# A change to a kernel

A Trainium2 kernel in Tile. Each change is traced through the code before it is run; then its result is given, and at the end why.

## The inputs

From the reference program:

~~~python
D_MODEL = 1024
BATCH = 1
SEQ = 512
DEPTH = 1
HEAD_DIM = 64
ATTN_HEADS = 8
DILATION_GROUPS = ((128, 1), (512, 4), (2048, 16))
N_GROUPS = len(DILATION_GROUPS)
ATTN_WIDTH = ATTN_HEADS * HEAD_DIM
QKV_WIDTH = N_GROUPS * ATTN_WIDTH
BLOCK = 128
ROPE_THETA = 10000.0
NEG_INF = -1e30
SSM_GROUP = 16
SSM_GROUPS = 32
SSM_WIDTH = SSM_GROUP * SSM_GROUPS
SSM_STATE = 64
DT_MIN = 1e-3
DT_MAX = 1e-1
N_BRANCH = 2
IN_WIDTH = 3 * QKV_WIDTH + SSM_WIDTH + N_BRANCH * D_MODEL
D_FF = -(-(8 * D_MODEL) // (3 * 256)) * 256
DN_ALPHA = (2.0 * DEPTH) ** 0.25
DN_BETA = (8.0 * DEPTH) ** -0.25
LN_EPS = 1e-5
kernel_name = "dilated_attn_s5_gated_hybrid_deepnorm"
~~~

The reference program's inputs, by name, type and shape:

~~~text
x: float32 [1, 512, 1024]
w_in: float32 [1, 1024, 7168]
b_gate: float32 [1, 2, 1024]
w_attn_br: float32 [1, 512, 1024]
w_ssm_br: float32 [1, 512, 1024]
w_out: float32 [1, 1024, 1024]
ssm_a_re: float32 [1, 32, 64]
ssm_a_im: float32 [1, 32, 64]
ssm_log_dt: float32 [1, 32]
ssm_b_re: float32 [1, 32, 64, 16]
ssm_b_im: float32 [1, 32, 64, 16]
ssm_c_re: float32 [1, 32, 16, 64]
ssm_c_im: float32 [1, 32, 16, 64]
ssm_d: float32 [1, 512]
w_glu: float32 [1, 512, 1024]
ln1_g: float32 [1, 1024]
ln1_b: float32 [1, 1024]
w_ff_gate: float32 [1, 1024, 2816]
w_ff_up: float32 [1, 1024, 2816]
w_ff_down: float32 [1, 2816, 1024]
ln2_g: float32 [1, 1024]
ln2_b: float32 [1, 1024]
~~~

## The kernel

This version passes the check below. Parts that the changes do not touch are left out, as marked.

~~~python
import math
from collections import deque
from contextlib import ExitStack
import numpy as np
import concourse.bass as bass
import concourse.tile as tile
from concourse import mybir
F32 = mybir.dt.float32
F32R = mybir.dt.float32r
I32 = mybir.dt.int32
AF = mybir.ActivationFunctionType
ALU = mybir.AluOpType
P = 128
S = 512
D = 1024
KT = D // P
NTT = S // P
DFF = 2816
NFF = DFF // P
NH = 8
NPAIR = 4
NG = 32
NGP = 16
ALPHA = 2.0 ** 0.25
EPS = 1e-5
RND = 12582912.0
NEG = -1e30
STEPS = [("u", 0, un, c) for un in range(2) for c in range(2)]
for _g in range(3):
    for _which, _un in ((("v", 0), ("v", 1), ("k", 0), ("k", 1), ("q", 0), ("q", 1)) if _g == 0 else
                        (("k", 0), ("v", 0), ("q", 0), ("k", 1), ("v", 1), ("q", 1))):
        STEPS += [(_which, _g, _un, _c) for _c in range(2)]
STEPS += [("g", 0, un, c) for un in range(8) for c in range(2)]
N_GLU = len(STEPS)
N_BR = N_GLU + 4
N_OUT = N_BR + 8
N_FF = N_OUT + 8
N_DOWN = N_FF + 2 * NFF
NLAST = 4
A0, A1 = 17, 35
class Later:
    def __init__(self, eng):
        self.eng, self.ops = eng, deque()
    def __getattr__(self, name):
        fn = getattr(self.eng, name)
        return lambda *a, **k: self.ops.append((fn, a, k))
    def take(self, n):
        while n > 0 and self.ops:
            fn, a, k = self.ops.popleft()
            fn(*a, **k)
            n -= 1
    def take_from(self, other, n):
        for _ in range(n):
            self.ops.append(other.ops.popleft())
    def interleave(self, *others):
        sizes = [len(o.ops) for o in others]
        while any(o.ops for o in others):
            o = max(((len(o.ops) / max(s, 1), -j) for j, (o, s) in enumerate(zip(others, sizes))))
            self.ops.append(others[-o[1]].ops.popleft())
class Weights:
    def __init__(self, nc, pool, split):
        self.nc, self.split_to = nc, split
        self.units, self.raw, self.views = [], {}, {}
        self.free = deque((pool, n) for n in range(3))
        self.held = deque()
        self.pool = pool
        self.n_dma = self.n_split = 0
    def add(self, src, k, slot=None):
        self.units.append((src, k, slot))
    def load(self):
        m = self.n_dma
        if m == len(self.units):
            return
        self.n_dma += 1
        self.raw[m] = self.pool.tile([P, 2048], F32, tag="wraw", name=f"raw{m}", bufs=2)
        self.nc.sync.dma_start(self.raw[m], self.units[m][0])
    def take_slot(self, n):
        pool, j = self.free.popleft()
        self.held.append((pool, j))
        hi = pool.tile([P, 1024], F32R, tag=f"whi{j}", name=f"whi{j}_{n}", bufs=1)
        lo = pool.tile([P, 1024], F32R, tag=f"wlo{j}", name=f"wlo{j}_{n}", bufs=1)
        return hi, lo
    def put(self, n, hi, lo):
        k = self.units[n // 2][1]
        self.views[n] = tuple(z.rearrange("p (k c) -> p k c", k=k) for z in (hi, lo))
    def split(self):
        n = self.n_split
        if n == 2 * len(self.units):
            return
        self.n_split += 1
        m, u = divmod(n, 2)
        slot = self.units[m][2]
        if slot is None:
            hi, lo = self.take_slot(n)
        else:
            z = slot(f"w{n}", F32R)
            hi, lo = z[:, 0:1024], z[:, 1024:2048]
        self.split_to(hi, lo, self.raw[m][:, 1024 * u : 1024 * (u + 1)])
        self.put(n, hi, lo)
        if u == 1:
            del self.raw[m]
            self.load()
    def release(self):
        self.free.append(self.held.popleft())
        self.split()
def emit(ctx, tc, i, out):
    nc = tc.nc
    pe, dve, act, pool, sp = nc.tensor, nc.vector, nc.scalar, nc.gpsimd, nc.sync
    cp = ctx.enter_context(tc.tile_pool(name="cp", bufs=1))
    wp = ctx.enter_context(tc.tile_pool(name="wp", bufs=1))
    ap_ = ctx.enter_context(tc.tile_pool(name="ap_", bufs=4))
    ps = ctx.enter_context(tc.tile_pool(name="ps", bufs=1, space=bass.MemoryType.PSUM))
    dr = ctx.enter_context(tc.tile_pool(name="dr", bufs=1, space=bass.MemoryType.DRAM))
    def bank(n, name):
        return ps.tile([P, 512], F32, tag=f"b{n}", name=name)
    def ring(*ns):
        state = [0]
        def nxt(name):
            state[0] += 1
            return bank(ns[(state[0] - 1) % len(ns)], name)
        return nxt
    dense, scores, turned, outs = ring(0, 1, 2), ring(3, 4), ring(5, 6), ring(7)
    def split(hi, lo, src, scale=None):
        if scale is None:
            act.copy(hi, src)
            dve.tensor_tensor(lo, src, hi.bitcast(F32), op=ALU.subtract)
        else:
            act.mul(hi, src, scale)
            dve.scalar_tensor_tensor(lo, src, scale, hi.bitcast(F32), op0=ALU.mult, op1=ALU.subtract)
    def mm3(dst, a, b, first, last):
        pe.matmul(dst, a[0], b[0], start=first, stop=False)
        pe.matmul(dst, a[0], b[1], start=False, stop=False)
        pe.matmul(dst, a[1], b[0], start=False, stop=last)
    def act_pair(name):
        hi = [ap_.tile([P, 4, 512], F32R, tag="act", name=f"{name}_hi{j}") for j in range(2)]
        lo = [ap_.tile([P, 4, 512], F32R, tag="act", name=f"{name}_lo{j}") for j in range(2)]
        return hi, lo
    def kslice(pair, k, cols=slice(None)):
        return pair[0][k // 4][:, k % 4, cols], pair[1][k // 4][:, k % 4, cols]
    pa_ctx = ExitStack()
    pa = pa_ctx.enter_context(tc.tile_pool(name="pa", bufs=1))
    at = pa_ctx.enter_context(tc.tile_pool(name="at", bufs=2))
    def big(n, name, dt=F32):
        return pa.tile([P, 2048], dt, tag=f"big{n}", name=name)
    def gat(n, name, dt=F32):
        return pa.tile([P, 2048], dt, tag=f"gat{n}", name=name)
    w = Weights(nc, wp, split)
    w.add(None, 8)
    for n in range(2, N_GLU, 2):
        kind, g, un, _ = STEPS[n]
        if kind == "u":
            w.add(i["w_in"][1], 8)
        elif kind == "g":
            w.add(i["w_in"][20 + un], 8)
        else:
            w.add(i["w_in"][2 + 6 * g + 2 * "kqv".index(kind) + un], 4 if kind == "v" else 8)
    for un in range(2):
        w.add(i["w_glu"][un], 4)
# ... lines 159 to 168 left out
    warm = at.tile([P, 512], F32, tag="tv", name="warm")
    pool.memset(warm, 0.0)
    wb_ = dense("warm_b")
    wact = at.tile([P, 1], F32, tag="wact", name="wact", bufs=1)
    act.activation(wact, warm[:, 0:1], AF.Exp)
    for _ in range(3):
        pe.matmul(wb_, warm[:, 0:P], warm, start=True, stop=True)
    ident = cp.tile([P, P], F32, name="ident")
    xr = [big(4 + j, f"x_raw{j}") for j in range(2)]
    xp = act_pair("x")
    small = pa.tile([P, 3, NGP], F32, name="small")
    wu0 = big(0, "wu0_raw").rearrange("p (e k c) -> p e k c", e=2, k=8)
    wu0_src = i["w_in"][0].rearrange("p (e k c) -> p e k c", e=2, k=8)
    sp.dma_start(xr[0][:, 0:1024], i["xT"][:, 0:1024])
    act.dma_start(wu0[:, :, 0:4], wu0_src[:, :, 0:4])
    sp.dma_start(small, i["ssm_small"])
    sp.dma_start(xr[0][:, 1024:2048], i["xT"][:, 1024:2048])
    act.dma_start(wu0[:, :, 4:8], wu0_src[:, :, 4:8])
    sp.dma_start(xr[1][:, 0:1024], i["xT"][:, 2048:3072])
    sp.dma_start(xr[1][:, 1024:2048], i["xT"][:, 3072:4096])
    w.n_dma = 1
    w.n_split = 2
    w.load()
    rope = pa.tile([P, 2, 512], F32, name="rope")
    masks = pa.tile([P, 2, 256], F32, name="masks")
    bgate = pa.tile([P, 16], F32, name="bgate")
# ... lines 195 to 197 left out
    dmat = pa.tile([P, 8, 16], F32, name="dmat")
    sp.dma_start(sm, i["ssm_bc"])
    w.load()
    sp.dma_start(dmat, i["dmat"])
    sp.dma_start(bgate, i["bgate"])
    sp.dma_start(ident, i["ident"])
    sp.dma_start(rope, i["rope"])
    sp.dma_start(masks, i["masks"])
    late = Later(dve)
    t16s = big(8, "t16s").rearrange("p (n g) -> p n g", g=NGP)
    n16 = iter(range(128))
    def t16():
        return t16s[:, next(n16), :]
    def ts(o, a, s1, op0, s2=None, op1=None, eng=dve):
        if s2 is None:
            eng.tensor_scalar(o, a, s1, None, op0=op0)
        else:
            eng.tensor_scalar(o, a, s1, s2, op0=op0, op1=op1)
    def stt(o, a, s1, b, op0, op1, eng=dve):
        eng.scalar_tensor_tensor(o, a, s1, b, op0=op0, op1=op1)
    def tt(o, a, b, op, eng=dve):
        eng.tensor_tensor(o, a, b, op=op)
    def nearest(o, a, scale, eng):
        ts(o, a, scale, ALU.mult, eng=eng)
        ts(o, o, RND, ALU.add, eng=eng)
        ts(o, o, RND, ALU.subtract, eng=eng)
    def exp16(o, a, eng):
        w0, w1, w2, w3, w4, w5 = (t16() for _ in range(6))
        wi = t16().bitcast(I32)
        wj = t16().bitcast(I32)
        ts(w0, a, -160.0, ALU.max, 140.0, ALU.min, eng=eng)
        nearest(w1, w0, 1.4426950408889634, eng)
        stt(w2, w1, -0.693359375, w0, ALU.mult, ALU.add, eng=eng)
        ts(w4, w1, 0.5, ALU.mult, eng=eng)
        stt(w2, w1, 2.12194440e-4, w2, ALU.mult, ALU.add, eng=eng)
        ts(w4, w4, RND, ALU.add, eng=eng)
        ts(w3, w2, 1.9875691500e-4, ALU.mult, eng=eng)
        ts(w4, w4, RND, ALU.subtract, eng=eng)
        stt(w3, w3, 1.3981999507e-3, w2, ALU.add, ALU.mult, eng=eng)
        tt(w5, w1, w4, ALU.subtract, eng=eng)
        stt(w3, w3, 8.3334519073e-3, w2, ALU.add, ALU.mult, eng=eng)
        ts(wi, w4, 127.0, ALU.add, 8388608.0, ALU.mult, eng=eng)
        stt(w3, w3, 4.1665795894e-2, w2, ALU.add, ALU.mult, eng=eng)
        ts(wj, w5, 127.0, ALU.add, 8388608.0, ALU.mult, eng=eng)
        stt(w3, w3, 1.6666665459e-1, w2, ALU.add, ALU.mult, eng=eng)
        stt(w3, w3, 5.0000001201e-1, w2, ALU.add, ALU.mult, eng=eng)
        tt(w3, w3, w2, ALU.mult, eng=eng)
        stt(w3, w3, 1.0, w2, ALU.add, ALU.add, eng=eng)
        tt(w3, w3, wi.bitcast(F32), ALU.mult, eng=eng)
        tt(o, w3, wj.bitcast(F32), ALU.mult, eng=eng)
    def sincos16(a, parts):
# ... lines 249 to 255 left out
        tt(y2, y, y, ALU.mult, eng=r0)
        ts(s, y2, -1.9515295891e-4, ALU.mult, eng=r0)
        ts(c, y2, 2.443315711809948e-5, ALU.mult, eng=r0)
        stt(s, s, 8.3321608736e-3, y2, ALU.add, ALU.mult, eng=r0)
        stt(c, c, -1.388731625493765e-3, y2, ALU.add, ALU.mult, eng=r0)
        stt(s, s, -1.6666654611e-1, y2, ALU.add, ALU.mult, eng=r0)
        stt(c, c, 4.166664568298827e-2, y2, ALU.add, ALU.mult, eng=r0)
        tt(s, s, y, ALU.mult, eng=r0)
        stt(c, c, -0.5, y2, ALU.add, ALU.mult, eng=r0)
        tt(s, s, y, ALU.add, eng=r0)
        ts(c, c, 1.0, ALU.add, eng=r0)
        for _ in range(3):
            r1.ops.append(r0.ops.popleft())
        ts(q1, n, -0.5, ALU.add, eng=r1)
        nearest(q1, q1, 0.5, r1)
        stt(q2, q1, -2.0, n, ALU.mult, ALU.add, eng=r1)
        ts(q0, q1, -0.5, ALU.add, eng=r1)
        nearest(q0, q0, 0.5, r1)
        stt(q1, q0, -2.0, q1, ALU.mult, ALU.add, eng=r1)
        ts(q0, q2, -1.0, ALU.mult, 1.0, ALU.add, eng=r1)
        ts(q1, q1, -2.0, ALU.mult, 1.0, ALU.add, eng=r1)
        late.take_from(r1, 3)
        late.interleave(r0, r1, *parts)
        so, co = t16(), t16()
        tt(so, q0, s, ALU.mult, eng=late)
        tt(co, q0, c, ALU.mult, eng=late)
        tt(p0, q2, c, ALU.mult, eng=late)
        tt(p1, q2, s, ALU.mult, eng=late)
        tt(so, so, p0, ALU.add, eng=late)
        tt(co, co, p1, ALU.subtract, eng=late)
        tt(so, so, q1, ALU.mult, eng=late)
        tt(co, co, q1, ALU.mult, eng=late)
        return so, co
    def cmul(eng, dst_r, dst_i, ar, ai, br, bi, t0, t1):
        eng.tensor_tensor(dst_r, ar, br, op=ALU.mult)
        eng.tensor_tensor(t0, ai, bi, op=ALU.mult)
        eng.tensor_tensor(dst_i, ar, bi, op=ALU.mult)
        eng.tensor_tensor(t1, ai, br, op=ALU.mult)
        eng.tensor_tensor(dst_r, dst_r, t0, op=ALU.subtract)
        eng.tensor_tensor(dst_i, dst_i, t1, op=ALU.add)
    def bc(a, n):
        return a.unsqueeze(2).broadcast_to([P, NGP, n])
    ptmp = pa.tile([P, 2, NGP, 4], F32, name="ptmp")
    def powers(t, eng):
        for n0 in (1, 2, 4):
            lim = min(t.shape[3], 2 * n0 + 1)
            s, m = slice(n0 + 1, lim), lim - n0 - 1
            cmul(eng, t[:, 0, :, s], t[:, 1, :, s], t[:, 0, :, 1 : m + 1], t[:, 1, :, 1 : m + 1],
                 bc(t[:, 0, :, n0], m), bc(t[:, 1, :, n0], m), ptmp[:, 0, :, :m], ptmp[:, 1, :, :m])
    are, aim, ldt = (small[:, j, :] for j in range(3))
    dtt, er, cr, ci, den, w0, w1, w2, w3, w4 = (t16() for _ in range(10))
    pw = pa.tile([P, 2, NGP, 9], F32, name="pw")
    a8 = pa.tile([P, 2, NGP, 8], F32, name="a8")
    a64 = pa.tile([P, 2, NGP], F32, name="a64")
    neg = pa.tile([P, 2, NGP], F32, name="neg")
    pwn = pa.tile([P, NGP, 8], F32, name="pwn")
    a8n, a64n = neg[:, 0], neg[:, 1]
    ar1, ai1 = pw[:, 0, :, 1], pw[:, 1, :, 1]
    la, lb = Later(dve), Later(dve)
    exp16(dtt, ldt, la)
    tt(den, are, are, ALU.mult, eng=lb)
    tt(w0, aim, aim, ALU.mult, eng=lb)
    for z in (pw, a8):
        lb.memset(z[:, 0, :, 0], 1.0)
        lb.memset(z[:, 1, :, 0], 0.0)
    tt(den, den, w0, ALU.add, eng=lb)
    lb.reciprocal(den, den)
    late.interleave(la, lb)
    tt(er, are, dtt, ALU.mult, eng=late)
    tt(dtt, aim, dtt, ALU.mult, eng=late)
    exp16(er, er, la)
    so, co = sincos16(dtt, [la])
    tt(ar1, er, co, ALU.mult, eng=late)
    tt(ai1, er, so, ALU.mult, eng=late)
    ts(w1, ar1, -1.0, ALU.add, eng=la)
    tt(w2, ai1, aim, ALU.mult, eng=la)
    tt(ci, ai1, are, ALU.mult, eng=la)
    tt(cr, w1, are, ALU.mult, eng=la)
    tt(w3, w1, aim, ALU.mult, eng=la)
    tt(cr, cr, w2, ALU.add, eng=la)
    tt(ci, ci, w3, ALU.subtract, eng=la)
    tt(cr, cr, den, ALU.mult, eng=la)
    tt(ci, ci, den, ALU.mult, eng=la)
    powers(pw, lb)
    bb = pa.tile([P, 2, NGP, 16], F32, name="bb")
    btmp = [zt[:, 256 * j : 256 * (j + 1)].rearrange("p (g h) -> p g h", g=NGP) for j in range(2)]
    b_raw = sm[:, 0].rearrange("p r (g h) -> p r g h", h=16)
    c_raw = sm[:, 1].rearrange("p r (g h) -> p r g h", h=16)
    cmul(la, bb[:, 0], bb[:, 1], bc(cr, 16), bc(ci, 16), b_raw[:, 0], b_raw[:, 1], *btmp)
    late.interleave(la, lb)
    ts(pwn, pw[:, 1, :, 0:8], -1.0, ALU.mult, eng=late)
    n_powers = len(late.ops)
    def step_powers():
        ts(bgate, bgate, 0.5, ALU.mult, eng=late)
        late.tensor_copy(a8[:, :, :, 1], pw[:, :, :, 8])
        powers(a8, late)
        cmul(late, a64[:, 0], a64[:, 1], a8[:, 0, :, 7], a8[:, 1, :, 7], a8[:, 0, :, 1], a8[:, 1, :, 1],
             ptmp[:, 0, :, 0], ptmp[:, 1, :, 0])
        ts(a8n, a8[:, 1, :, 1], -1.0, ALU.mult, eng=late)
        ts(a64n, a64[:, 1], -1.0, ALU.mult, eng=late)
    w.put(0, *w.take_slot(0))
    w.put(1, *w.take_slot(1))
    for q in range(4):
        for k in (2 * q, 2 * q + 1):
            split(xp[0][k // 4][:, k % 4, :], xp[1][k // 4][:, k % 4, :], xr[k // 4][:, 512 * (k % 4) : 512 * (k % 4) + 512])
            if q < 2:
                e, ks = k % 2, slice(4 * q, 4 * q + 4)
                split(w.views[e][0][:, ks], w.views[e][1][:, ks], wu0[:, e, ks])
            late.take(3)
    zds = [at.tile([P, 512], F32, tag="tv", name=f"zd{j}") for j in range(2)]
    def outer(eng, dst, a, b, bn, gh):
        nq = 1 if eng is pool else 2
        n = 8 // nq
        for q in range(nq):
            gs = slice(8 * gh + n * q, 8 * gh + n * (q + 1))
            ds = slice(n * q, n * (q + 1))
            sh = [P, n, 8, 16]
            z = (zt if nq == 1 else zds[q]).rearrange("p (g j h) -> p g j h", g=n, j=8)
            ar, ai = (a[:, r, gs].unsqueeze(2).broadcast_to(sh) for r in range(2))
            br, bi = (b[:, r, gs, 0:8].unsqueeze(3).broadcast_to(sh) for r in range(2))
            dre, dim = dst[:, ds, 0], dst[:, ds, 1]
            eng.tensor_tensor(dre, ar, br, op=ALU.mult)
            eng.tensor_tensor(z, ai, bi, op=ALU.mult)
            eng.tensor_tensor(dre, dre, z, op=ALU.subtract)
            if bn is not None:
                bm = bn[:, gs, 0:8].unsqueeze(3).broadcast_to(sh)
                eng.tensor_tensor(dim, ar, bm, op=ALU.mult)
            else:
                eng.tensor_tensor(dim, ar, bi, op=ALU.mult)
            eng.tensor_tensor(z, ai, br, op=ALU.mult)
            eng.tensor_tensor(dim, dim, z, op=ALU.add if bn is None else ALU.subtract)
    def by_group(t):
        return t.rearrange("p (g r j h) -> p g r j h", g=8, r=2, j=8)
    zss = [by_group(gat(1 + gh, f"zs{gh}")) for gh in range(2)]
    cat = [by_group(gat(3, "ca0")), by_group(big(6, "ca1"))]
    pmT = [None, None]
    ca = [None, None]
    bb2 = prep[:, 0:512].rearrange("p (a g h) -> p a g h", a=2, h=16)
    def pool_half():
        outer(pool, zss[0], bb, pw[:, :, :, 1:9], None, 0)
        outer(pool, cat[0], c_raw, pw, pwn, 0)
    def turn_b():
        for r in range(2):
            for par in range(2):
                sp.dma_start(bb2[64 * r : 64 * r + 64, par], bb[64 * par : 64 * par + 64, r])
    def turn_c(gh):
        ca[gh] = gat(1 + gh, f"cas{gh}").rearrange("p (a g e) -> p a g e", a=2, g=8)
        tf = cat[gh].rearrange("p g r j h -> p r g (j h)")
        for r in range(2):
            for par in range(2):
                sp.dma_start(ca[gh][64 * r : 64 * r + 64, par], tf[64 * par : 64 * par + 64, r])
    def make_pm(gh):
        pmT[gh] = big((0, 7)[gh], f"pmT{gh}").rearrange("p (g r m) -> p g r m", g=8, r=2)
        zf = zss[gh].rearrange("p g r j h -> p (g r) (j h)")
        pf = pmT[gh].rearrange("p g r m -> p (g r m)")
        for q in range(4):
            b = scores(f"pt{gh}{q}")
            for e in range(4):
                pe.transpose(b[:, 128 * e : 128 * e + 128], zf[:, 4 * q + e, :], ident)
            act.copy(pf[:, 512 * q : 512 * (q + 1)], b)
    kdr = dr.tile([NG, 16, 240], F32, name="kdr")
    tm = [None, None]
    zer = pa.tile([16, 1, 112], F32, name="zer")
    pool.memset(zer, 0.0)
    act.dma_start(kdr.rearrange("g h e -> h g e")[:, :, 0:112], zer.broadcast_to([16, NG, 112]))
    def make_k():
        ksb = big(1, "ksb")[:, 0:1024].rearrange("p (a e) -> p a e", a=8)
        for q2 in range(2):
# ... lines 424 to 430 left out
                              start=True, stop=True, tile_position=(0, 32 * q))
            for q in range(4):
                rows = slice(32 * q, 32 * q + 16)
                act.copy(ksb[rows, 4 * q2 : 4 * q2 + 4, :], b[rows].rearrange("p (g e) -> p g e", g=4))
        for q in range(4):
            rows = slice(32 * q, 32 * q + 16)
            dve.tensor_tensor(ksb[rows, :, 0:16], ksb[rows, :, 0:16], dmat[rows], op=ALU.add)
            sp.dma_start(kdr.rearrange("(a q) h e -> q h a e", q=4)[q][:, :, 112:240], ksb[rows])
        for j in range(2):
            tm[j] = big((6, 0)[j], f"tm{j}").rearrange("p (g m) -> p g m", g=16)
        for j in range(8):
            for h in range(2):
                sp.dma_start(tm[h][16 * (7 - j) : 16 * (7 - j) + 16],
                             kdr.rearrange("g h e -> h g e")[:, 16 * h : 16 * h + 16, 16 * (7 - j) : 16 * (7 - j) + 128])
    def proj_tile(ws, name, mid=None):
        b = dense(name)
        for k in range(KT):
            if k == 4 and mid:
                mid()
            mm3(b, (ws[0][:, k, :], ws[1][:, k, :]), kslice(xp, k), k == 0, k == KT - 1)
        return b
    udr = dr.tile([512, 512], F32, name="udr")
    ydr = dr.tile([512, 512], F32, name="ydr")
    ssm = {}
    def u_evac(b, n):
        act.copy(ssm["usb"][:, n, :].rearrange("p (j c) -> p c j", j=8), b.rearrange("p (c j) -> p c j", j=8))
    def u_first():
        ssm["usb"] = big(1, "usb").rearrange("p (q t) -> p q t", q=4)
        bs = [dense(f"pu0{e}") for e in range(2)]
        for q in range(4):
            for e in range(2):
                for k in (2 * q, 2 * q + 1):
                    mm3(bs[e], (w.views[e][0][:, k, :], w.views[e][1][:, k, :]), kslice(xp, k), k == 0, k == KT - 1)
        for e in range(2):
            u_evac(bs[e], e)
    def u_turn():
        sp.dma_start(udr.rearrange("(q p) t -> p q t", p=P), ssm["usb"])
        ssm["ut"] = big(2, "ut").rearrange("p (g c) -> p g c", g=NG)
        for j in range(8):
            sp.dma_start(ssm["ut"][16 * (7 - j) : 16 * (7 - j) + 16],
                         udr.rearrange("(g h) (j c) -> j h g c", h=16, j=8)[j])
    def state_inputs(r):
        ut = ssm["ut"]
        if r == 0:
            ssm["sst"] = big(8, "sst").rearrange("p (r g c) -> p r g c", r=2, g=NGP)
        for hf in range(2):
            b = (scores, turned)[r](f"sb{r}{hf}")
            for gp in range(8 * hf, 8 * hf + 8):
                for par in range(2):
                    pe.matmul(b[64 * par : 64 * par + 64, 64 * (gp % 8) : 64 * (gp % 8) + 64],
                              pmT[hf][:, gp % 8, r, 64 * par : 64 * par + 64], ut[:, 2 * gp + par, :],
                              start=True, stop=True)
            act.copy(ssm["sst"][:, r, 8 * hf : 8 * hf + 8, :], b.rearrange("p (g c) -> p g c", g=8))
    gx = pa.tile([P, 2, 8, NGP], F32, name="gx")
    e1 = pa.tile([P, 2, NGP], F32, name="e1")
    e2 = pa.tile([P, 2, NGP], F32, name="e2")
    def scan():
        sv = ssm["sst"].rearrange("p r g (b s) -> p r g b s", s=8)
        c1, c2 = (zt[:, 256 * j : 256 * (j + 1)].rearrange("p (r g b) -> p r g b", r=2, g=NGP) for j in range(2))
        sh4 = [P, 2, NGP, 8]
        m_r = a8[:, 0, :, 1].unsqueeze(1).unsqueeze(3).broadcast_to(sh4)
        m_i, m_n = (z.unsqueeze(2).broadcast_to(sh4[:1] + sh4[2:]) for z in (a8[:, 1, :, 1], a8n))
        for s in range(1, 8):
            last, cur = sv[:, :, :, :, s - 1], sv[:, :, :, :, s]
            pool.tensor_tensor(c1, last, m_r, op=ALU.mult)
            pool.tensor_tensor(c2[:, 0], last[:, 1], m_n, op=ALU.mult)
            pool.tensor_tensor(c2[:, 1], last[:, 0], m_i, op=ALU.mult)
            pool.tensor_tensor(cur, cur, c1, op=ALU.add)
            pool.tensor_tensor(cur, cur, c2, op=ALU.add)
        pool.memset(gx[:, :, 0, :], 0.0)
        pool.tensor_copy(gx[:, :, 1, :], sv[:, :, :, 0, 7])
        q_r = a64[:, 0].unsqueeze(1).broadcast_to([P, 2, NGP])
        for b in range(1, 7):
            pool.tensor_tensor(e1, gx[:, :, b], q_r, op=ALU.mult)
            pool.tensor_tensor(e2[:, 0], gx[:, 1, b], a64n, op=ALU.mult)
            pool.tensor_tensor(e2[:, 1], gx[:, 0, b], a64[:, 1], op=ALU.mult)
            pool.tensor_tensor(e1, e1, e2, op=ALU.add)
            pool.tensor_tensor(gx[:, :, b + 1, :], e1, sv[:, :, :, b, 7], op=ALU.add)
        hst = gat(3, "hst").rearrange("p (r g b s) -> p r g b s", r=2, g=NGP, b=8)
        hsh = [P, NGP, 8, 8]
        gr, gi = (gx[:, r].rearrange("p b g -> p g b").unsqueeze(3).broadcast_to(hsh) for r in range(2))
        qr, qi = (a8[:, r].unsqueeze(2).broadcast_to(hsh) for r in range(2))
        cmul(late, hst[:, 0], hst[:, 1], gr, gi, qr, qi,
             *(z.rearrange("p (g b s) -> p g b s", g=NGP, b=8) for z in (zt, prep[:, 0:1024])))
        for r in range(2):
            late.tensor_tensor(hst[:, r, :, :, 1:8], hst[:, r, :, :, 1:8], sv[:, r, :, :, 0:7], op=ALU.add)
        ssm["hst"] = hst
    def turn_s():
        late.take(100)
        h2 = big(8, "h2").rearrange("p (a g c) -> p a g c", a=2, g=NGP)
        hf = ssm["hst"].rearrange("p r g b s -> p r g (b s)")
        for r in range(2):
            for par in range(2):
                sp.dma_start(h2[64 * r : 64 * r + 64, par], hf[64 * par : 64 * par + 64, r])
        ssm["h2"] = h2
    def ssm_out(q):
        if q == 0:
            ssm["ysb"] = gat(0, "ysb").rearrange("p (g c) -> p g c", g=NG)
        ysb, ut, h2 = ssm["ysb"], ssm["ut"], ssm["h2"]
        b = turned(f"yb{q}")
        for gl in range(8):
# ... lines 532 to 536 left out
        y2 = at.tile([P, 512], F32, tag="sw", name=f"y2_{q}")
        act.square(y2, b)
        ts(y2, y2, 0.044715, ALU.mult, 1.0, ALU.add)
        tt(y2, y2, b, ALU.mult)
        act.activation(y2, y2, AF.Tanh, scale=math.sqrt(2.0 / math.pi))
        stt(ysb[:, 8 * q : 8 * q + 8, :].rearrange("p g c -> p (g c)"), y2, 1.0, b, ALU.add, ALU.mult)
    def turn_y():
        yv = ydr.rearrange("(g h) (i c) -> i h g c", h=16, i=8)
        for j in range(8):
            sp.dma_start(yv[j], ssm["ysb"][16 * j : 16 * j + 16])
        ssm["ych"] = gat(3, "ych")
        sp.dma_start(ssm["ych"].rearrange("p (q t) -> p q t", q=4), ydr.rearrange("(q p) t -> p q t", p=P))
    st = [pa.tile([P, 2, 4, NH], F32, name=f"st{j}") for j in range(2)]
    oa = [None, None]
    def qk_tile(dv, ws, g, hp, name, mid):
        b = proj_tile(ws, f"p{name}{hp}", mid)
        sw = at.tile([P, 512], F32, tag="sw", name=f"sw{name}{hp}")
        cq = at.tile([P, 512], F32, tag="cq", name=f"cq{name}{hp}")
        dve.stream_shuffle(sw, b, list(range(16, 32)) + list(range(16)))
        tt(cq, b, rope[:, 0, :], ALU.mult)
        (dve if g < 2 else pool).tensor_tensor(sw, sw, rope[:, 1, :], op=ALU.mult)
        if g == 0:
            tt(dv[:, hp, :], cq, sw, ALU.add)
        else:
            tt(dv[:, hp, :].rearrange("p (r n) -> p n r", r=4), cq.rearrange("p (n r) -> p n r", r=4),
               sw.rearrange("p (n r) -> p n r", r=4), ALU.add)
    def v_tile(dv, ws, un, tt2, g, name, mid):
        b = dense(f"p{name}{un}{tt2}")
        for th in range(2):
# ... lines 566 to 568 left out
            for k in range(KT):
                xh, xl = kslice(xp, k)
                if g == 0:
                    xh, xl = (z[:, 128 * tb : 128 * tb + 128] for z in (xh, xl))
                else:
                    xh, xl = (z.rearrange("p (n r) -> p r n", r=4)[:, tb, :] for z in (xh, xl))
                mm3(b[:, 256 * th : 256 * th + 256], (xh, xl),
                    (ws[k // 4][0][:, k % 4, :], ws[k // 4][1][:, k % 4, :]), k == 0, k == KT - 1)
        act.copy(dv[:, 2 * tt2 : 2 * tt2 + 2, 256 * un : 256 * un + 256], b.rearrange("p (b c) -> p b c", b=2))
    units = {}
    def attn_keys(kind, blk):
        if kind == 0:
            return [(qkv[0], kb) for kb in range(max(blk - 1, 0), blk + 1)]
        return [(qkv[1], blk), (qkv[2], blk)]
    def attn_scores(kind, h, b2):
# ... lines 584 to 587 left out
        for e in range(2):
# ... lines 589 to 593 left out
            if kind == 0:
# ... lines 595 to 597 left out
                mk = masks[:, 0, 256 - n : 256]
            else:
                for c, (z, kb) in enumerate(ks):
                    pe.matmul(so[:, 128 * c : 128 * c + 128], z[0][rows, hp, qs],
# ... lines 602 to 605 left out
        for blk, ks, n, so, mk in pts:
            sx = at.tile([P, 256], F32, tag="sx", name=f"sx{kind}{h}{blk}")
            pt = at.tile([P, 256], F32, tag="pt", name=f"pt{kind}{h}{blk}")
            mneg, zsum = st[kind][:, 0, blk, h : h + 1], st[kind][:, 1, blk, h : h + 1]
            dve.tensor_tensor_reduce(sx[:, :n], so, mk, -0.125, 3e38, ALU.add, ALU.min, mneg)
            act.activation(pt[:, :n], sx[:, :n], AF.Exp, bias=mneg, scale=-1.0, accum_out=zsum)
            res.append((blk, ks, n, pt))
        units[kind, h, b2] = res
    def attn_turn(kind, h, b2):
# ... lines 615 to 620 left out
        tv = at.tile([P, 512], F32, tag="tv", name=f"tv{kind}{h}{b2}")
        if pts[0][2] == 256:
            act.copy(tv, tb)
        else:
            act.copy(tv[:, 0:128], tb[:, 0:128])
            act.copy(tv[:, 256:512], tb[:, 256:512])
        units[kind, h, b2] = pts, tv
    def attn_values(kind, h, b2):
# ... lines 629 to 639 left out
        if hh == 1 and b2 == 1:
            if hp == 0:
                oa[kind] = big((8, 3)[kind], f"oa{kind}").rearrange("p (q t) -> p q t", q=4)
            act.copy(oa[kind][:, hp, :], ob)
    merged = {}
    def merge_stats():
        sel = at.tile([8, NPAIR, P], F32, tag="sw", name="sel")
        sp.dma_start(sel, i["sel"])
        stt_ = big(0, "sts")
        sts = [[stt_[0:8, 512 * (2 * k + e) : 512 * (2 * k + e + 1)] for e in range(2)] for k in range(2)]
        for kind in range(2):
            for e in range(2):
# ... lines 652 to 654 left out
                if kind == 0:
                    dve.tensor_copy(sts[kind][e], b[0:8])
                else:
                    dve.tensor_copy(sts[kind][e].rearrange("p (n r) -> p r n", r=4),
                                    b[0:8].rearrange("p (r n) -> p r n", r=4))
        mg = at.tile([8, 512], F32, tag="sw", name="mg")
        zg = at.tile([8, 512], F32, tag="cq", name="zg")
        tt(mg, sts[0][0], sts[1][0], ALU.min)
        for kind in range(2):
            tt(sts[kind][0], mg, sts[kind][0], ALU.subtract)
            act.activation(sts[kind][0], sts[kind][0], AF.Exp)
            tt(sts[kind][1], sts[kind][0], sts[kind][1], ALU.mult)
        tt(zg, sts[0][1], sts[1][1], ALU.add)
        dve.reciprocal(zg, zg)
        selr = at.tile([8, NPAIR, P], F32R, tag="tv", name="selr")
# ... lines 670 to 672 left out
        for kind in range(2):
            tt(sts[kind][0], sts[kind][0], zg, ALU.mult)
            split(whl[kind][0], whl[kind][1], sts[kind][0])
        merged.update(sel=selr, w=whl)
        for j, n in ((5, "h"), (6, "l")):
            merged[n] = big(j, f"at{n}", F32R).rearrange("p (q t) -> p q t", q=4)
    def merge_pair(hp):
        wb = [turned(f"wb{hp}{k}") for k in range(2)]
        for kind in range(2):
            for e in range(2):
                pe.matmul(wb[kind], merged["sel"][:, hp, :], merged["w"][kind][e], start=(e == 0), stop=(e == 1))
        tt(oa[0][:, hp, :], oa[0][:, hp, :], wb[0], ALU.mult)
        a1 = at.tile([P, 512], F32, tag="cq", name=f"a1{hp}")
        tt(a1.rearrange("p (n r) -> p n r", r=4), oa[1][:, hp, :].rearrange("p (r n) -> p n r", r=4),
           wb[1].rearrange("p (n r) -> p n r", r=4), ALU.mult)
        tt(a1, a1, oa[0][:, hp, :], ALU.add)
        split(merged["h"][:, hp, :], merged["l"][:, hp, :], a1)
    gts = [None] * 4
    def gate_tile(ws, un, c, mid):
        ch = 2 * un + c
        if ch % 4 == 0:
            gts[ch // 4] = gat((1, 2, 0, 3)[ch // 4], f"gt{ch // 4}").rearrange("p (q t) -> p q t", q=4)
        b = proj_tile(ws, f"pg{ch}", mid)
        act.activation(gts[ch // 4][:, ch % 4, :], b, AF.Tanh, bias=bgate[:, ch : ch + 1], scale=0.5)
    gluin = {}
    def split_y():
        yh, yl = (big(j, f"y{n}", F32R) for j, n in ((4, "h"), (1, "l")))
        split(yh, yl, ssm["ych"], 0.5)
        gluin["y"] = [z.rearrange("p (q t) -> p q t", q=4) for z in (yh, yl)]
    qkv = [None] * 3
    fill = {}
    def at_step(n, fn, *a):
        fill.setdefault(n, []).append((fn, a))
    def run_fill(n):
        for fn, a in fill.pop(n, ()):
            fn(*a)
    def at_dve():
        outer(late, zss[1], bb, pw[:, :, :, 1:9], None, 1)
        outer(late, cat[1], c_raw, pw, pwn, 1)
        step_powers()
    for n in range(5, 18):
        at_step(0.5 * n, late.take, 4)
    at_step(3.5, u_turn)
    at_step(4, turn_b)
    at_step(7, make_pm, 0)
    at_step(7, make_pm, 1)
    at_step(8, state_inputs, 0)
    at_step(8.5, state_inputs, 1)
    at_step(9, turn_c, 0)
    at_step(9, turn_c, 1)
    at_step(9.5, scan)
    at_step(11.5, make_k)
    for n in range(30, 33):
        at_step(0.5 * n, late.take, 3)
    at_step(16.5, turn_s)
    for q in range(4):
        at_step(18.5 + 0.5 * q, ssm_out, q)
    at_step(20.5, turn_y)
    order = [(2 * hp + hh, b2) for hp in range(NPAIR) for b2 in range(2) for hh in range(2)]
    for kind, first in ((0, A0), (1, A1)):
        for j, o in enumerate(order):
            at_step(first + j + 2, attn_values, kind, *o)
            at_step(first + j + 1, attn_turn, kind, *o)
            at_step(first + j, attn_scores, kind, *o)
    at_step(52, merge_stats)
    at_step(51, split_y)
    for hp in range(NPAIR):
        at_step(N_GLU - 1.5 + hp, merge_pair, hp)
    late.take(20)
    w.split()
    u_first()
    late.take(25)
    w.release()
    w.release()
    late.take(200)
    pool_half()
    at_dve()
    for n in range(2, N_GLU):
        kind, g, un, c = STEPS[n]
        def mid(n=n):
            run_fill(n)
        if kind == "u":
            u_evac(proj_tile(w.views[n], f"pu{un}{c}", mid), 2 * un + c)
        elif kind == "g":
            gate_tile(w.views[n], un, c, mid)
        else:
            if un == 0 and c == 0:
                dv = big({"k": (4, 1, 0), "q": (5, 2, 5), "v": (3, 7, 6)}[kind][g], f"{kind}{g}")
                if qkv[g] is None:
                    qkv[g] = [None] * 3
                qkv[g]["qkv".index(kind)] = dv.rearrange("p (b c) -> p b c", b=4)
            dv = qkv[g]["qkv".index(kind)]
            if kind == "v":
                v_tile(dv, (w.views[n - c], w.views[n - c + 1]), un, c, g, f"v{g}", mid)
            else:
                qk_tile(dv, w.views[n], g, 2 * un + c, f"{kind}{g}", mid)
        if kind != "v":
            w.release()
        elif c == 1:
            w.release()
            w.release()
        run_fill(n + 0.5)
    gh_, gl_ = (big(j, f"g{n}", F32R).rearrange("p (q t) -> p q t", q=4) for j, n in ((7, "h"), (0, "l")))
    glu = ring(0, 1, 2, 3)
    for n in range(4):
        ws = w.views[N_GLU + n]
        bs = []
        for e in range(2):
            b = glu(f"gl{n}{e}")
            co = slice(128 * e, 128 * e + 128)
            for k in range(4):
                mm3(b, (ws[0][:, k, co], ws[1][:, k, co]), (gluin["y"][0][:, k, :], gluin["y"][1][:, k, :]), k == 0, k == 3)
            bs.append(b)
        run_fill(N_GLU + n)
        th = at.tile([P, 512], F32, tag="sw", name=f"th{n}")
        act.activation(th, bs[1], AF.Tanh, scale=0.5)
        stt(th, th, 1.0, bs[0], ALU.add, ALU.mult)
        split(gh_[:, n, :], gl_[:, n, :], th, 0.5)
# ... lines 791 to 793 left out
    for u in range(4):
# ... lines 795 to 805 left out
        for c in range(2):
            ch = 2 * u + c
            t0, t1 = gts[ch // 4][:, ch % 4, :], gts[2 + ch // 4][:, ch % 4, :]
            m2 = at.tile([P, 512], F32, tag="sw", name=f"m2{ch}")
            m1 = at.tile([P, 512], F32, tag="cq", name=f"m1{ch}")
            stt(m1, t0, 1.0, bb_[0][c], ALU.add, ALU.mult)
            stt(m2.rearrange("p (c i) -> p c i", i=8), t1.rearrange("p (c i) -> p c i", i=8), 1.0,
                bb_[1][c].rearrange("p (i c) -> p c i", i=8), ALU.add, ALU.mult)
            (dve if u == 3 else pool).tensor_tensor(m1, m1, m2, op=ALU.add)
            hi, lo = kslice(mx, ch)
            split(hi, lo, m1, 0.5)
        w.release()
    pa_ctx.close()
    pb = ctx.enter_context(tc.tile_pool(name="pb", bufs=1))
    bt = ctx.enter_context(tc.tile_pool(name="bt", bufs=2))
    w.free.extend((pb, n) for n in range(3, 5))
    def ffslot(name, dt=F32):
        return pb.tile([P, 2048], dt, tag="ff", name=name, bufs=11)
    xn = [ffslot(f"xn{j}").rearrange("p (t d) -> p t d", t=2) for j in range(2)]
    lnb = ffslot("lnb").rearrange("p (e d) -> p e d", e=2)
    hn = pb.tile([P, NTT, D], F32, name="hn")
    epsb = pb.tile([P, 1], F32, name="epsb")
    pool.memset(epsb, -0.5)
    def rstd(mv):
        ts(mv[:, 2:3], mv[:, 1:2], EPS, ALU.add)
        pool.tensor_tensor(mv[:, 3:4], mv[:, 2:3], epsb, op=ALU.pow)
    def normalize(z, mv, ln, shared, done=None):
        if shared:
            nm = bt.tile([P, 1], F32, tag="nm", name="nm")
            stt(nm, mv[:, 0:1], -1.0, mv[:, 3:4], ALU.mult, ALU.mult)
        for e in (1, 0) if shared else (0, 1):
            cs = slice(512 * e, 512 * e + 512)
            if shared and e == 1:
                act.activation(z[:, cs], z[:, cs], AF.Identity, bias=nm, scale=mv[:, 3:4])
                pool.tensor_tensor(z[:, cs], z[:, cs], ln[:, 0, cs], op=ALU.mult)
                pool.tensor_tensor(z[:, cs], z[:, cs], ln[:, 1, cs], op=ALU.add)
            else:
                stt(z[:, cs], z[:, cs], mv[:, 0:1], ln[:, 0, cs], ALU.subtract, ALU.mult)
                stt(z[:, cs], z[:, cs], mv[:, 3:4], ln[:, 1, cs], ALU.mult, ALU.add)
# ... lines 845 to 849 left out
    bst1 = [bt.tile([P, 2, 6], F32, name=f"bsta{t}", bufs=1) for t in range(NTT)]
    hp_ = tuple([ffslot(f"h{n}{j}", F32R).rearrange("p (k t) -> p k t", k=4) for j in range(2)] for n in "hl")
    def wo_mm(d, n, t):
        ws = w.views[N_OUT + n]
        for k in range(2):
            kk = 2 * (n % 4) + k
            mm3(d, kslice(mx, kk, slice(128 * t, 128 * t + 128)), (ws[0][:, k, :], ws[1][:, k, :]), kk == 0, kk == KT - 1)
    def wo_out(d, t, e):
        cs = slice(512 * e, 512 * e + 512)
        stt(hn[:, t, cs], xn[t // 2][:, t % 2, cs], ALPHA, d, ALU.mult, ALU.add)
        dve.bn_stats(bst1[t][:, e, :], hn[:, t, cs])
    hturn = ring(4, 5, 6, 7)
    def turn_h(t):
        z = hn[:, t, :]
        tsl = slice(128 * t, 128 * t + 128)
        for j in range(2):
            b = hturn(f"hb{t}{j}")
            for e in range(4):
                k = 4 * j + e
                pe.transpose(b[:, 128 * e : 128 * e + 128], z[:, 128 * k : 128 * k + 128], ident)
            split(hp_[0][j][:, :, tsl], hp_[1][j][:, :, tsl], b.rearrange("p (e c) -> p e c", e=4))
    od = [bank(4 + t, f"wo0{t}") for t in range(NTT)]
    for n in range(4):
        for t in range(NTT):
            wo_mm(od[t], n, t)
        if n < 3:
# ... lines 876 to 878 left out
            if n == 1:
                for j in range(2):
                    sp.dma_start(xn[j], i["x"].rearrange("(t p) d -> p t d", p=P)[:, 2 * j : 2 * j + 2, :])
                sp.dma_start(lnb, i["ln1"].unsqueeze(0).broadcast_to([P, 2, D]))
    for t in range(NTT):
        wo_out(od[t], t, 0)
    od = [bank(t, f"wo1{t}") for t in range(NTT)]
    w.release()
    mvs = [bt.tile([P, 4], F32, name=f"mva{t}", bufs=1) for t in range(NTT)]
# ... lines 888 to 904 left out
    def ff_mm(f, e, cs):
        if (f, e) not in fb:
            fb[f, e] = bank((2 * f + e) % 8, f"fg{f}{e}")
        ws = w.views[N_FF + 2 * f + e]
        for k in range(KT):
            mm3(fb[f, e][:, cs], (ws[0][:, k, :], ws[1][:, k, :]), kslice(hp_, k, cs), k == 0, k == KT - 1)
    def ff_gate(f):
        if f % 2 == 0:
# ... lines 913 to 915 left out
            else:
                slot = ap_.tile([P, 4, 512], F32R, tag="act", name=f"ff{f // 2}")
                ffs.append(slot.rearrange("p (e c) t -> p e c t", e=2))
        cur = ffs[-1]
        th = bt.tile([P, 512], F32, tag="fth", name=f"fth{f}")
        act.activation(th, fb[f, 0], AF.Tanh, scale=0.5)
        stt(th, th, 1.0, fb[f, 0], ALU.add, ALU.mult)
        tt(th, th, fb[f, 1], ALU.mult)
# ... lines 924 to 938 left out
    lnb2 = ffslot("lnb2").rearrange("p (e d) -> p e d", e=2)
    act.dma_start(lnb2, i["ln2"].unsqueeze(0).broadcast_to([P, 2, D]))
    acc = [[bank((4 + 2 * t + e) % 8, f"dn{t}{e}") for e in range(2)] for t in range(NTT)]
    def down(k, t, cs):
        f, c = k // 2, k % 2
        ws = w.views[N_DOWN + k]
        e, o = cs.start // 512, cs.start % 512
        mm3(acc[t][e][:, o : o + cs.stop - cs.start],
            (ffs[f][:, 0, c, 128 * t : 128 * t + 128], ffs[f][:, 1, c, 128 * t : 128 * t + 128]),
            (ws[0][:, 0, cs], ws[1][:, 0, cs]), k == 0, k == NFF - 1)
# ... lines 949 to 953 left out
    for t in range(NTT):
        z = hn[:, t, :]
        last = t == NTT - 1
        bst = bt.tile([P, 3, 6], F32, tag="bst", name=f"bstb{t}")
        mv = bt.tile([P, 4], F32, tag="mv", name=f"mvb{t}")
# ... lines 959 to 966 left out
        normalize(z, mv, lnb2, not last,
                  lambda cs: sp.dma_start(out[128 * t : 128 * t + 128, cs], z[:, cs]))
def constants():
    f32 = np.float32
    half = 32
    inv = (f32(10000.0) ** (-np.arange(half, dtype=f32) / f32(half))).astype(f32)
    ang = (np.arange(S, dtype=f32)[:, None] * inv[None, :]).astype(f32).astype(np.float64)
    p = np.arange(P)
    fr = ((p % 64) // 32) * 16 + p % 16
    sgn = np.where((p % 32) >= 16, 1.0, -1.0)
    cos = np.cos(ang).astype(f32).T[fr]
    sin = (np.sin(ang).astype(f32).T[fr] * sgn[:, None]).astype(f32)
    rope = np.stack([cos, sin], 1)
    q = np.arange(P)[:, None]
    j = np.arange(P)[None, :]
    prev, cur = j >= q, j <= q
    ph = (j <= q) & ((q - j) % 4 == 0)
# ... lines 984 to 990 left out
def layout(a):
    x = a["x"][0]
    w = a["w_in"][0]
    hd = np.concatenate([np.arange(0, 16), np.arange(32, 48), np.arange(16, 32), np.arange(48, 64)])
    perm = (np.arange(NH)[:, None] * 64 + hd[None, :]).reshape(-1)
    parts = [w[:, 4608:5120]]
    for g in range(3):
# ... lines 998 to 1001 left out
    def units(m, nk, cols):
        k, c = m.shape
        t = m.reshape(k // (nk * P), nk, P, c // cols, cols).transpose(0, 3, 2, 1, 4)
        return np.ascontiguousarray(t.reshape(-1, P, nk * cols))
    def pairs(m, nk, cols):
        k, c = m.shape
        t = m.reshape(nk, P, c // (2 * cols), 2, cols).transpose(2, 1, 3, 0, 4)
        return t.reshape(-1, P, 2 * nk * cols)
    glu = np.stack([a["w_glu"][0][:, :512].reshape(512, 4, P), a["w_glu"][0][:, 512:].reshape(512, 4, P)], 2)
    gu = np.stack([a["w_ff_gate"][0].reshape(D, NFF, P), a["w_ff_up"][0].reshape(D, NFF, P)], 2).reshape(D, 2 * DFF)
    parts = [units(p, 8, 256) if j in (3, 6, 9) else pairs(p, 8, P) for j, p in enumerate(parts)]
    def state(m):
        return m.reshape(NGP, 2, 64, *m.shape[2:]).transpose(1, 2, 0, *range(3, m.ndim + 1)).reshape(P, NGP, *m.shape[2:])
    are, aim = state(a["ssm_a_re"][0]), state(a["ssm_a_im"][0])
    ldt = state(np.broadcast_to(a["ssm_log_dt"][0][:, None], (NG, 64)))
    br, bi = (state(a[n][0]).reshape(P, 256) for n in ("ssm_b_re", "ssm_b_im"))
    cr, ci = (state(a[n][0].transpose(0, 2, 1)).reshape(P, 256) for n in ("ssm_c_re", "ssm_c_im"))
# ... lines 1019 to 1032 left out
def build(inputs):
# ... lines 1034 to 1037 left out
    aps = {k[3:]: nc.dram_tensor(k, v.shape, mybir.dt.from_np(v.dtype), kind="ExternalInput").ap()
           for k, v in arrays.items()}
    out = nc.dram_tensor("out_dram", (S, D), F32, kind="ExternalOutput").ap()
# ... lines 1041 to 1045 left out
def kernel(**inputs):
    from concourse.bass_utils import run_bass_kernel_spmd
    nc, arrays = build(inputs)
    r = run_bass_kernel_spmd(nc, [arrays], core_ids=[0])
    return np.asarray(r.results[0]["out_dram"]).reshape(1, S, D)
~~~

## The check

Each version is built for the chip and then run in the instruction-level simulator with its race detector on. The run must end, and the outputs must be finite and agree with the reference within bounds. A version can fail by a data race, a semaphore race, a deadlock, NaN or inf, wrong values, a read of memory that it has not written, or a refusal by the build. The simulator fills memory that was never written with NaN and refuses most reads of bytes that still belong to an earlier tile. Tile gives a tile its slot at its first write; tiles of one tag take their slots in the order in which the code first writes them, while other ready work may be reordered; a deadlock over slots is found when the kernel is built. The race detector takes semaphore waits and drains, with what follows from them, as order. Queue order serves between TensorE's matmuls and transposes, except in the row-tile case below; on another engine it does not order a compute instruction's write after an earlier compute instruction's read, whatever the distance. It also counts as data races, when nothing orders them, two engines on one PSUM bank and 32-partition quadrant, reads included; two matmuls from different row tiles of one tiling mode into one bank and quadrant; and two Pool instructions in which different Q7 cores both read or both write the same 16 partitions, the cores being counted from each operand's start partition. A wait on an engine's compute instruction covers its earlier compute instructions. Most reads of SBUF or PSUM bytes last written under another tensor's name are refused, padding included.

## Change 1, to the kernel above

~~~diff
--- before.py
+++ after.py
@@ -27,7 +27,7 @@
 NEG = -1e30
 STEPS = [("u", 0, un, c) for un in range(2) for c in range(2)]
 for _g in range(3):
-    for _which, _un in ((("v", 0), ("v", 1), ("k", 0), ("k", 1), ("q", 0), ("q", 1)) if _g == 0 else
+    for _which, _un in ((("v", 0), ("k", 0), ("v", 1), ("k", 1), ("q", 0), ("q", 1)) if _g < 2 else
                         (("k", 0), ("v", 0), ("q", 0), ("k", 1), ("v", 1), ("q", 1))):
         STEPS += [(_which, _g, _un, _c) for _c in range(2)]
 STEPS += [("g", 0, un, c) for un in range(8) for c in range(2)]
@@ -464,7 +464,7 @@
         for e in range(2):
             u_evac(bs[e], e)
     def u_turn():
-        sp.dma_start(udr.rearrange("(q p) t -> p q t", p=P), ssm["usb"])
+        act.dma_start(udr.rearrange("(q p) t -> p q t", p=P), ssm["usb"])
         ssm["ut"] = big(2, "ut").rearrange("p (g c) -> p g c", g=NG)
         for j in range(8):
             sp.dma_start(ssm["ut"][16 * (7 - j) : 16 * (7 - j) + 16],
@@ -710,20 +710,26 @@
         outer(late, zss[1], bb, pw[:, :, :, 1:9], None, 1)
         outer(late, cat[1], c_raw, pw, pwn, 1)
         step_powers()
-    for n in range(5, 18):
-        at_step(0.5 * n, late.take, 4)
+    def end_prep():
+        late.take(n_powers)
+        pool_half()
+        at_dve()
+    at_step(2, late.take, 30)
+    at_step(2.5, end_prep)
+    for n in range(6, 30):
+        at_step(0.5 * n, late.take, 3 if n < 12 else 2)
     at_step(3.5, u_turn)
     at_step(4, turn_b)
-    at_step(7, make_pm, 0)
+    at_step(6.5, make_pm, 0)
     at_step(7, make_pm, 1)
-    at_step(8, state_inputs, 0)
-    at_step(8.5, state_inputs, 1)
-    at_step(9, turn_c, 0)
-    at_step(9, turn_c, 1)
-    at_step(9.5, scan)
-    at_step(11.5, make_k)
-    for n in range(30, 33):
-        at_step(0.5 * n, late.take, 3)
+    at_step(7.5, state_inputs, 0)
+    at_step(8, state_inputs, 1)
+    at_step(8.5, turn_c, 0)
+    at_step(8.5, turn_c, 1)
+    at_step(9, scan)
+    at_step(10, make_k)
+    for n in range(29, 33):
+        at_step(0.5 * n, late.take, 2)
     at_step(16.5, turn_s)
     for q in range(4):
         at_step(18.5 + 0.5 * q, ssm_out, q)
@@ -738,15 +744,12 @@
     at_step(51, split_y)
     for hp in range(NPAIR):
         at_step(N_GLU - 1.5 + hp, merge_pair, hp)
-    late.take(20)
+    late.take(8)
     w.split()
     u_first()
-    late.take(25)
+    late.take(30)
     w.release()
     w.release()
-    late.take(200)
-    pool_half()
-    at_dve()
     for n in range(2, N_GLU):
         kind, g, un, c = STEPS[n]
         def mid(n=n):
~~~

### Trace

1. The hunks, in order.
- `STEPS`: groups 0 and 1 now run v0, k0, v1, k1, q0, q1. This touches the order of weight units, the slots whi0..2/wlo0..2, and the first writes of tags big3, big4, big5 (group 0) and big7, big1, big2 (group 1).
- `u_turn`: the store of `usb` to `udr` moves from the sp queue to the act queue.
- The fill table: a new `end_prep` at step 2.5; `late.take` counts are respread (3 or 2 per half step from 3 to 14.5); `make_pm`, `state_inputs`, `turn_c`, `scan` and `make_k` move earlier; the tail takes become four of 2.
- Before the main loop: `late.take(20)` becomes 8, 25 becomes 30, and the drain, `pool_half()` and `at_dve()` leave for `end_prep`.

2. Weight order. `w.add(...)` runs over `range(2, N_GLU, 2)` of the same `STEPS`, so each unit follows its step. Slots: 0 and 1 are taken, `w.split()` makes 2, and two releases make 3 and 4. So at step n, the first of a kind's two steps, views n, n+1 and n+2 exist.
A v step at c = 0 needs n and n+1. Step 4 (v0) holds 4, 5, 6 and step 5 releases twice; step 8 (v1) holds 8, 9, 10; step 20 (v1 of group 1) holds 20, 21, 22. Three slots are enough in any order of kinds, because every kind takes two steps and returns two slots.

3. Tags under the new order. The group 0 v at step 4 takes big3, k at step 6 takes big4 (last `x_raw0`, consumed by the splits before the loop), and q at step 12 takes big5.
Group 1: v at 16 takes big7 after `pmT1`, whose last reader is `state_inputs` at 8. k at 18 takes big1 after `ksb`, last used in `make_k` at 10. q at 24 takes big2 after `ut`, whose last reader is `ssm_out(3)` at 20. Each new writer comes in the code after the last old reader.
Attention kind 0 begins at A0 = 17, after q1 at 15. Group 1 is complete at 27, before A1 = 35. Nothing here is out of order. The left-out lines of `v_tile` (566 to 568) presumably hold its call of `mid`; the argument below does not rest on the exact spot.

4. The store on the act queue. `act.dma_start(udr..., ssm["usb"])` is a plain DRAM write from SBUF. The Trainium skill's DMA page lets SP and ACT both issue plain DMAs, and says that a dependent DMA needs the first one's completion semaphore whatever the queue. `udr` is a DRAM pool tile, so Tile derives the wait for the eight sp loads. All of `usb` is written by steps 2 and 3 (`u_evac` with n = 2, 3) before 3.5. That closes.

5. Does `end_prep` empty the prep work before its users? `n_powers = len(late.ops)` is the whole count at that point. Later takes only shrink the queue, and `take` stops when it is empty, so `late.take(n_powers)` at 2.5 drains it. `pool_half()` then reads complete `bb`, `pw` and `pwn`. `turn_b` at 4 reads `bb` afterwards. Closed.

6. What `at_dve()` queues, now from 2.5 on. `outer` on `late` has nq = 2 and six operations per q, so 12 for `zss[1]` and 12 for `cat[1]`: operations 1 to 24.
`step_powers`: `bgate` is 25 and the copy into `a8[..., 1]` is 26. `powers(a8)` has shape[3] = 8, so n0 = 1, 2, 4 gives three `cmul` of six: 27 to 44. The `a64` `cmul` is 45 to 50, `a8n` is 51 and `a64n` is 52. The total is 52.

7. When are they issued? `for n in range(6, 30)` takes 3 for n = 6..11 and 2 for n = 12..29.
First trip: step 3, total 3. After step 5.5: 18. After step 7 (n = 14): 24. After 8.5 (n = 17): 30. After 9 (n = 18): 32. After 14.5: 54, capped by what is queued.
The old schedule took 4 at each of n = 5..17, which is 52 through step 8.5.

8. Consumers against those counts. `make_pm(1)` at 7 needs operations 1 to 12; 24 are issued. `turn_c(1)` at 8.5 needs 13 to 24; 30 are issued. `make_pm(0)` and `turn_c(0)` use the pool half, issued at 2.5. `state_inputs(0)` at 7.5 follows both `make_pm` calls. `make_k` at 10 follows `turn_b` and `turn_c`; its printed operands are made by then, and lines 424 to 430 are left out. These hold.

9. `scan` at 9: the takes were registered earlier than `scan`, so at step 9 the list runs `late.take(2)` and then `scan`, with 32 operations issued. Is everything it reads written? It reads `a8[:, 0, :, 1]` and `a8[:, 1, :, 1]` (operation 26, issued).
It also reads `m_n`, made from `a8n = neg[:, 0]`, in `pool.tensor_tensor(c2[:, 0], last[:, 1], m_n, op=ALU.mult)` at s = 1. `a8n` is operation 51. Then come `q_r = a64[:, 0]` (operations 45 to 50) and `a64n` (operation 52). None of them has been issued.

10. Could another line write these first? `neg` is written only by the two `ts` calls ending `step_powers`, and `a64` only by its `cmul`. No `memset` touches either; the deferred ones cover `pw` and `a8` columns 0. The direct takes before the loop come before `at_dve()` has queued anything, and `turn_s`'s `late.take(100)` is at 16.5.
Operations 51 and 52 come out at n = 28 (step 14), five steps after `scan`. Tile follows the order in which instructions are issued in code, so it sees the read first and treats the later write as one that must follow it. No wait can supply the value.

11. The same step traced on: `scan` appends its eight `late` operations behind the remaining 20, and `turn_s` at 16.5 takes all that is left. So the tail order is intact and nothing is lost; only the pool reads come before their data.

12. Forecast. The step order, slots, tags and the act store hold. The certain fault is `scan` at step 9 reading `neg` and `a64` with 32 of 52 queued operations issued, independent of schedule. `neg` has no write before that read at all, so the first failure should be a read of memory never written. NaN spreading from it would be a later form of the same fault, and a build-time complaint about the unwritten tile is a lesser possibility.

Verdict before the run: it reads memory that it has not written, or goes out of bounds (chance of passing: 3 in 100).

### Result

The version read memory that it had not written, or went out of bounds.

~~~text
RuntimeError: Attempt to read data for sbuf tensor neg_121 (id: 29) accessed memory that's uninitialized
~~~

## Trying a fix

Step 9 of the trace found this fault: `neg_121` is the tile `neg`, whose `a8n` half is operation 51 of 52, while 32 are issued when `scan` runs at step 9. The repair must issue all 52 first, yet keep the eight operations that `scan` queues, which reuse `prep`, behind `make_k` at 10.

~~~diff
--- before.py
+++ after.py
@@ -717,6 +717,6 @@
     at_step(2, late.take, 30)
     at_step(2.5, end_prep)
-    for n in range(6, 30):
-        at_step(0.5 * n, late.take, 3 if n < 12 else 2)
+    for n in range(6, 19):
+        at_step(0.5 * n, late.take, 4)
     at_step(3.5, u_turn)
     at_step(4, turn_b)
~~~

Thirteen takes of four, from step 3 through 9, issue exactly 52, and the take at 9 is registered before `scan`. Ending there matters: continued takes would overwrite `bb2` in `prep` before `make_k`, which likely reads it, while the four tail takes of two now cover all eight operations of `hst`. The moved preparation, step order, earlier `scan` and act store stay. The remaining risk is a fault hidden behind this one, perhaps in left-out lines. Chance of passing: 85 in 100.

The patched version passed the check.

The run confirms that thirteen takes of four, 52 by step 9, cure the fault; the patched version was not run on a chip. The reason for ending the takes there is not tested: that `make_k` reads `bb2` is a guess at left-out lines. Of the eight operations, only the fourth writes `prep[:, 0:1024]`, and the last addition of the `cmul` reads it. The patch gives up the lighter respread of takes up to 14.5. No run tested another hunk alone.

## Why change 1 failed

Tile orders conflicting accesses as they are issued, so no wait can supply a value that is written later. The passing kernel took 4 at each of 13 half steps, 52 in all by step 8.5, with `scan` at 9.5. The result would be wrong on a chip as well: the Pool engine would multiply by whatever SBUF held, and `a64`, also unissued, would be wrong too. This follows from the code.

The trace in hindsight. The forecast was right. Step 9 decided it, and the message confirms `neg`, not `a64`, as the first read refused. Step 10 rightly leaves no other writer.

Step 7 is false in "After 14.5: 54, capped by what is queued": `scan` adds eight, so 60 are queued and 54 is no cap; the second take at 14.5 makes it 56. Step 11 is false in "`turn_s` at 16.5 takes all that is left": 18 + 36 + 8 = 62 takes exceed 60 by step 16, so nothing is left. Step 1 lists `make_pm` among the calls that move earlier, but only `make_pm(0)` moves; `make_pm(1)` stays at 7. None of these touches the finding.

Step 3 guessed the left-out `mid` call in `v_tile`; step 9 is a v step, so the point of `scan` rests on it too. Step 8 leaves `make_k` partly open; the patched version passed with it at step 10.

To carry over. When a change re-paces a queue of deferred instructions and moves its consumers earlier, number the queued operations and compare, at each consumer's step, the count issued with the index of every operand's writer, the last ones included.
